# A change to a kernel

A Trainium2 kernel in Tile. Each change is traced through the code before it is run; then its result is given, and at the end why.

## The inputs

From the reference program:

~~~python
D_MODEL = 1024
BATCH = 1
SEQ = 512
DEPTH = 1
N_META = 16
NORM_EPS = 1e-6
SSM_WIDTH = D_MODEL // 2
SSM_GROUP = 16
SSM_GROUPS = SSM_WIDTH // SSM_GROUP
SSM_STATE = 64
ML_WIDTH = D_MODEL
ML_HEADS = 4
ML_HEAD_DIM = ML_WIDTH // ML_HEADS
ML_CHUNK = 64
ML_CONV = 4
ML_QKV_BLOCK = 4
PEER_HEADS = 8
PEER_NKEYS = 128
PEER_EXPERTS = PEER_NKEYS * PEER_NKEYS
PEER_TOPK = 16
PEER_QDIM = 256
PEER_HALF = PEER_QDIM // 2
PEER_TOKEN_BLOCK = 256
IN_COLS = SSM_WIDTH + 2 * ML_WIDTH + 2 * D_MODEL
kernel_name = "hybrid_s5_mlstm_peer_block"
~~~

The reference program's inputs, by name, type and shape:

~~~text
x: float32 [1, 512, 1024]
meta_tokens: float32 [16, 1024]
norm1_g: float32 [1, 1024]
w_in: float32 [1, 1024, 4608]
ssm_a_re: float32 [1, 32, 64]
ssm_a_im: float32 [1, 32, 64]
ssm_log_dt: float32 [1, 32]
ssm_b_re: float32 [1, 32, 64, 16]
ssm_b_im: float32 [1, 32, 64, 16]
ssm_c_re: float32 [1, 32, 16, 64]
ssm_c_im: float32 [1, 32, 16, 64]
ssm_d: float32 [1, 512]
ssm_w_glu: float32 [1, 512, 512]
ssm_b_glu: float32 [1, 512]
w_ssm_out: float32 [1, 512, 1024]
ml_conv_w: float32 [1, 4, 1024]
ml_conv_b: float32 [1, 1024]
ml_wq: float32 [1, 256, 4, 4]
ml_wk: float32 [1, 256, 4, 4]
ml_wv: float32 [1, 256, 4, 4]
ml_w_if: float32 [1, 3072, 8]
ml_b_if: float32 [1, 8]
ml_norm_g: float32 [1, 1024]
ml_skip: float32 [1, 1024]
w_ml_out: float32 [1, 1024, 1024]
w_out: float32 [1, 1024, 1024]
norm2_g: float32 [1, 1024]
peer_w_q: float32 [1, 1024, 2048]
peer_sub_keys: float32 [1, 8, 2, 128, 128]
peer_u: float32 [1, 16384, 1024]
peer_v: float32 [1, 16384, 1024]
final_norm_g: float32 [1024]
~~~

## The kernel

This version passes the check below. Parts that the changes do not touch are left out, as marked.

~~~python
import math
from contextlib import ExitStack
import numpy as np
import concourse.bass as bass
import concourse.tile as tile
from concourse import mybir
from concourse.masks import make_identity
from concourse._compat import with_exitstack
F32 = mybir.dt.float32
F32R = mybir.dt.float32r
BF16 = mybir.dt.bfloat16
F16 = mybir.dt.float16
I32 = mybir.dt.int32
U32 = mybir.dt.uint32
AF = mybir.ActivationFunctionType
OP = mybir.AluOpType
AX = mybir.AxisListType
PSUM = bass.MemoryType.PSUM
DRAM = bass.MemoryType.DRAM
P = 128
D = 1024
NK = D // P
# ... lines 23 to 25 left out
NT = S // P
# ... lines 27 to 30 left out
L = 8
NC_ = T // L
# ... lines 33 to 35 left out
PH = 8
NKEY = 128
TOPK = 16
NSEG = 2 * PH
NEG = -3.0e38
CNT = [TOPK // (a + 1) for a in range(TOPK)]
# ... lines 42 to 47 stand in the diff
TWO_PI = 2.0 * math.pi
MAGIC = 12582912.0
def f32(ap):
    return ap.bitcast(F32)
@with_exitstack
def tile_hybrid_block(ctx: ExitStack, tc: tile.TileContext, a: dict, out: bass.AP, dbg: dict | None = None):
    nc = tc.nc
    V, A, PE, GP, SY = nc.vector, nc.scalar, nc.tensor, nc.gpsimd, nc.sync
    def dump(name, ap):
        if dbg is not None and name in dbg:
            SY.dma_start(dbg[name], ap)
    cst = ctx.enter_context(tc.tile_pool(name="cst", bufs=1))
    dram = ctx.enter_context(tc.tile_pool(name="dram", bufs=1, space=DRAM))
    ident = cst.tile([P, P], F32, name="ident")
    make_identity(nc, ident)
    def split(hi, lo, src, eng=V):
        A.activation(hi, src, AF.Copy)
        return eng.tensor_tensor(lo, src, f32(hi), op=OP.subtract)
    def mm3(ps, lh, ll, rh, rl, first, last, pin=None):
        i_ = PE.matmul(ps, lh, rh, start=first, stop=False)
# ... lines 68 to 71 left out
    def rsqrt(o, e, t, p, pin=lambda i_: i_):
        i_ = pin(V.tensor_scalar(o.bitcast(I32), e.bitcast(I32), -0.5, float(0x5f3759df), op0=OP.mult, op1=OP.add))
        pin(V.tensor_tensor(t, o, o, op=OP.mult))
        pin(V.tensor_tensor(t, t, e, op=OP.mult))
        pin(V.tensor_scalar(p, t, 0.375, -1.25, op0=OP.mult, op1=OP.add))
        pin(V.tensor_tensor(t, t, p, op=OP.mult))
        pin(V.scalar_tensor_tensor(o, t, 1.875, o, op0=OP.add, op1=OP.mult))
        pin(V.tensor_tensor(t, o, o, op=OP.mult))
        pin(V.scalar_tensor_tensor(t, t, -0.5, e, op0=OP.mult, op1=OP.mult))
        return i_, pin(V.scalar_tensor_tensor(o, t, 1.5, o, op0=OP.add, op1=OP.mult))
    def rsqrt_cols(pool, ms, n, tag, scale=1.0, more=None, pin=lambda i_: i_):
# ... lines 83 to 85 left out
        elif scale == 1.0:
            V.tensor_scalar(e, ms, EPS, None, op0=OP.add)
        else:
            V.tensor_scalar(e, ms, scale, EPS, op0=OP.mult, op1=OP.add)
        o = pool.tile([P, n], F32, name=f"{tag}o", tag=f"{tag}o")
        t = pool.tile([P, n], F32, name=f"{tag}t", tag=f"{tag}t")
        p = pool.tile([P, n], F32, name=f"{tag}p", tag=f"{tag}p")
        rsqrt(o, e, t, p, pin)
# ... lines 94 to 100 stand in the diff
    xh, xl, blanks = front(tc, a, dbg, cst, dram, xnp, ident, h2d, xsd, gds, x0, qt01, dump, split, mm3, rsqrt, rsqrt_cols)
    peer(tc, a, out, dbg, cst, dram, xh, xl, blanks, ident, h2d, xsd, gds, x0, qt01, dump, split, mm3, rsqrt_cols)
def front(tc, a, dbg, cst, dram, xnp, ident, h2d, xsd, gds, x0, qt01, dump, split, mm3, rsqrt, rsqrt_cols):
    nc = tc.nc
    V, A, PE, GP, SY = nc.vector, nc.scalar, nc.tensor, nc.gpsimd, nc.sync
    es = ExitStack()
    with es:
        lng = es.enter_context(tc.tile_pool(name="lng", bufs=1))
        wp = es.enter_context(tc.tile_pool(name="wp", bufs=2))
        sm = es.enter_context(tc.tile_pool(name="sm", bufs=1))
# ... lines 111 to 125 left out
        def wload(src, name, nk=NK, eng=SY):
            raw = wp.tile([P, NK, P], F32, tag="wraw", name=f"{name}_w", bufs=2)
            eng.dma_start(raw[:, :nk] if len(src.shape) == 3 else raw.rearrange("p (b k) n -> p b k n", b=2), src)
            return raw
        def wblock(src, name, nk=NK, raw=None, on=None):
            if raw is None:
                raw = wload(src, name, nk)
# ... lines 133 to 135 left out
            h_ = A.activation(hi[:, :nk], raw[:, :nk], AF.Copy)
            if on is not None:
                highs.append(later(h_, on))
            i_ = tt(lo[:, :nk], raw[:, :nk], f32(hi[:, :nk]), OP.subtract, GP if nblk[0] == 2 or nblk[0] > NG + 8 else V)
            if nblk[0] > NG + 6 and blank:
                blanks.append(later(SY.dma_start(blank.pop(0), zero.unsqueeze(1).to_broadcast([P, 2, D])), i_))
# ... lines 142 to 146 left out
        def small(name, shape, src=None, eng=None, dt=F32):
            t = sm.tile(list(shape), dt, name=name)
            if src is not None:
                (eng or GP).dma_start(t, src)
            return t
        def tt(o, x, y, op, eng=V):
# ... lines 153 to 160 stand in the diff
        wu = [None] * 4
        for k in range(0, NK, 2):
            SY.dma_start(xr[k // 4][:, k % 4:k % 4 + 2], a["xt"][k // 2])
            if k < 4:
                wu[k // 2] = wload(a["w_in"][k // 2], f"wu{k // 2}", eng=A)
        par = sm.tile([P, sum(n for _, n in PAR)], F32, name="par")
        SY.dma_start(par, a["par"])
# ... lines 168 to 177 left out
        GP.memset(bif, 0.0)
        for n in range(2):
            GP.dma_start(bif[H * n:H * (n + 1)], a["b_if"][:, n:n + 1])
        phase["pool"] = p5.enter_context(tc.tile_pool(name="p5", bufs=1))
        parb = half("parb", "pD0", (P, 4, NP_, CH))
        SY.dma_start(parb.rearrange("p x q c -> p (x q c)"), a["parb"])
        b_r, b_i, c_r, c_i = (parb[:, n] for n in range(4))
        wif = half("wif", "pBr", (P, 3, NK, 4, 8))
        SY.dma_start(wif.rearrange("p n k d g -> p (n k d g)"), a["w_if"])
# ... lines 187 to 189 left out
        GP.memset(bmask, 1.0)
        GP.affine_select(bmask, bmask, pattern=[[-4, 32], [0, 4]], compare_op=OP.is_ge, fill=0.0, base=0,
                         channel_multiplier=1)
        GP.affine_select(bmask, bmask, pattern=[[4, 32], [0, 4]], compare_op=OP.is_ge, fill=0.0, base=3,
                         channel_multiplier=-1)
        def blockdiag(o, w, b0, nb, eng=GP):
            sh = [P, nb, 32, 4]
            tt(o.rearrange("p b (n d) -> p b n d", d=4), w[:, b0:b0 + nb].unsqueeze(2).to_broadcast(sh),
               bmask.unsqueeze(1).to_broadcast(sh), OP.mult, eng)
        ion = s5p[:, 5].rearrange("p q c -> p (q c)")[:, :NC_]
        GP.iota(ion, pattern=[[1, NC_]], base=0, channel_multiplier=0, allow_small_or_imprecise_dtypes=True)
        ones = small("ones", (P, 1))
        GP.memset(ones, 1.0)
# ... lines 203 to 209 left out
        for k in range(NK):
            x_, h_, l_ = (x[k // 4][:, k % 4] for x in (xr, xnh, xnl))
            xhs = A.activation(h_, x_, AF.Copy, scale=g1[:, k:k + 1])
# ... lines 213 to 219 left out
            elif k == NK - 1:
                wu[0] = wu0
                wu[1] = wblock(a["w_in"][1], "wu1", raw=wu[1], on=xhs)
        sq = half("sqt", "mix0")
        for k in range(NK):
            o = sq[:, (0, 1, 2, 3)[k] if k < 2 else 2 + k % 2]
            later(A.activation(o, xr[k // 4][:, k % 4], AF.Square), xhs)
            if k and k != 6:
                tt(sq[:, k // 7], sq[:, 2 if k == 7 else 0], o, OP.add)
# ... lines 229 to 254 left out
        V.tensor_scalar(nn, nn, MAGIC, None, op0=OP.subtract)
# ... lines 256 to 264 left out
        A.activation(m8, ar, AF.Exp, scale=float(L))
# ... lines 266 to 276 left out
        def cmul(o_r, o_i, x_r, x_i, y_r, y_i, t, eng=V):
# ... lines 278 to 317 left out
        ut = half("ut", "mix1", (P, 4, L, NC_))
# ... lines 319 to 336 left out
        V.tensor_reduce(wqk, wt4, axis=AX.X, op=OP.add)
# ... lines 338 to 348 left out
        V.tensor_scalar(r8, r8, float(L), None, op0=OP.mult)
# ... lines 350 to 353 left out
        V.tensor_scalar(nt_, nt_, MAGIC, None, op0=OP.subtract)
# ... lines 355 to 547 left out
        A.activation(et_, et_, AF.Exp, scale=-1.0)
        V.tensor_scalar(yt_, et_, 2.0, None, op0=OP.add)
# ... lines 550 to 555 left out
        V.scalar_tensor_tensor(zt_, zt_, 1.0, yt_, op0=OP.add, op1=OP.mult)
        V.tensor_scalar(xt_, xt_, 0.0, None, op0=OP.min)
# ... lines 558 to 568 left out
        V.tensor_tensor_scan(fl, rst, lf, 0.0, op0=OP.mult, op1=OP.add)
        V.tensor_tensor_scan(mr, lf, li, 0.0, op0=OP.add, op1=OP.max)
# ... lines 571 to 578 left out
        A.activation(em, mr, AF.Exp, scale=-1.0)
# ... lines 580 to 692 left out
        GP.affine_select(cmask, cmask, pattern=[[1, P]], compare_op=OP.is_ge, fill=-1.0e30, base=0,
                         channel_multiplier=-1)
# ... lines 695 to 804 left out
        def wout(c, slots):
            got = []
            for n in range(2):
                th = half(f"woh{c}{n}", slots[2 * n], (P, 4, 512), F32R)
                tl = half(f"wol{c}{n}", slots[2 * n + 1], (P, 4, 512), F32R)
                for m in range(2):
                    raw = wp.tile([P, 2, 512], F32, tag="wraw", name=f"wo{c}{n}{m}", bufs=2)
# ... lines 812 to 818 left out
        for i in range(NT):
            t = (x0, x12[:, 0], x12[:, 1], x3q[:, 0])[i]
            later(A.dma_start(t, a["x"][i * P:(i + 1) * P, :]), xhs)
            xs.append(t)
        g2, ss2 = None, []
        for c, slots in ((0, ("pA1", "pB0", "mix0", "xmt0")), (1, ("xct0", "xct1", "pA0", "pB1"))):
            wo = wout(c, slots)
            if c == 1:
                g2 = wp.tile([P, D], F32, tag="wraw", name="g2", bufs=2)
                A.dma_start(g2, a["g2"].to_broadcast([P, D]))
# ... lines 829 to 842 left out
            def query(s_, n):
                t = slice(n * S // 2, (n + 1) * S // 2)
                if n == 0:
                    qp.append(pmm(f"q{s_}"))
# ... lines 847 to 849 left out
            for i in range(NT):
# ... lines 851 to 856 left out
                if c == 0:
                    ss2.append(sm.tile([P, 2], F32, name=f"ss2{i}"))
                A.activation(sqj[:, cc], xs[i][:, cc], AF.Square, scale=1.0 / math.sqrt(D), accum_out=ss2[i][:, c:c + 1])
# ... lines 860 to 864 left out
                if i == 1:
                    xn12, xn3 = half("xn12", "pA1", (P, 2, D)), half("xn3", "pB0", (P, 2, D))
                xn = (xn12[:, 0], xn12[:, 1], xn3[:, 0])[i - 1] if i else x0
# ... lines 868 to 870 left out
                waiting.append((i, xn))
                if i < 2:
                    turned_(*waiting.pop())
            if c:
                for s_ in range(2):
                    query(s_, 0)
                    turned_(*waiting.pop(0))
                for s_ in range(2):
                    query(s_, 1)
        if dbg is not None and "h2" in dbg:
            SY.dma_start(dbg["h2"], h2d)
    return xh, xl, blanks
def peer(tc, a, out, dbg, cst, dram, xh, xl, blanks, ident, h2d, xsd, gds, x0, qt01, dump, split, mm3, rsqrt_cols):
    nc = tc.nc
    V, A, PE, GP, SY = nc.vector, nc.scalar, nc.tensor, nc.gpsimd, nc.sync
# ... lines 886 to 895 stand in the diff
    LAST = 3
    GS = 32768.0
    def tt(o, x, y, op, eng=V):
        eng.tensor_tensor(o, x, y, op=op)
    es = ExitStack()
    with es:
        pool = es.enter_context(tc.tile_pool(name="pp", bufs=1, reuse_waits="tile"))
# ... lines 903 to 909 stand in the diff
            if loop[0]:
# ... lines 911 to 936 stand in the diff
        xsi = pool.tile([P, NSIDE], I32, name="xsi")
        hsi = pool.tile([P, NSIDE], F32, name="hsi")
        xrep = qt01.rearrange("p a s -> p (a s)")
        pace = []
        rows = {}
        def after(ins, on):
# ... lines 943 to 956 stand in the diff
                    i_ = V.tensor_tensor(w0, w0, hsl, op=OP.mult)
            elif c == 0:
                i_ = V.tensor_scalar(ac0, g, w0[:, 0:1], None, op0=OP.mult)
            else:
                i_ = V.scalar_tensor_tensor(ac0, g, w0[:, c:c + 1], ac0, op0=OP.mult, op1=OP.add)
            return i_
# ... lines 963 to 965 left out
        pw = rp.enter_context(tc.tile_pool(name="pw", bufs=2, reuse_waits="tile"))
        rq = ExitStack()
        rw = rq.enter_context(tc.tile_pool(name="rq", bufs=2, reuse_waits="tile"))
        sv = [rm.tile([P, PH, 2, TOPK], F32, name=f"sv{i}") for i in range(NT)]
        si = [rm.tile([P, PH, 2, TOPK], U32, name=f"si{i}") for i in range(NT)]
        iot = rm.tile([P, P], F32, name="iot")
        GP.iota(iot, pattern=[[1, P]], base=0, channel_multiplier=0, allow_small_or_imprecise_dtypes=True)
        iob = rm.tile([P, P, 2], F16, name="iob")
# ... lines 974 to 980 stand in the diff
        tt(cpf[:, 0:1], cpf[:, 0:1], cpf[:, 1:2], OP.add)
        rk = rm.tile([P, 3, TOPK, PH], F16, name="rk")
        for n in (0, 1):
            r = 0
            x = [sum(CNT[:r]) if n == 0 else CNT[r - 1] if r else 0 for r in range(TOPK)]
            while r < (8, TOPK)[n]:
                e = r + 1
                while e < TOPK and x[e] == x[r]:
                    e += 1
                GP.memset(rk[:, n, r:e], float(x[r]))
                r = e
        V.tensor_copy(rk[:, 2], iot[:, :TOPK].unsqueeze(2).to_broadcast([P, TOPK, PH]))
        V.tensor_scalar(rk[:, 0, 8:], rk[:, 2, 8:], float(sum(CNT[:8]) - 8), None, op0=OP.add)
# ... lines 994 to 999 left out
        keys = rw.tile([P, NSEG, P], F32, name="keys", bufs=1)
        SY.dma_start(keys, a["keys"])
        lows = []
        def scores(s_):
            if s_ < 2:
                qt = qt01[:, s_]
            else:
                raw = rw.tile([P, NK, P], F32, tag="qraw", name=f"wq{s_}")
                SY.dma_start(raw, a["w_q"][s_])
                hi = rw.tile([P, NK, P], F32R, tag="qhi", name=f"wqh{s_}")
                lo = rw.tile([P, NK, P], F32R, tag="qlo", name=f"wql{s_}")
                lows.append(split(hi, lo, raw, GP))
# ... lines 1012 to 1014 left out
                qt = rw.tile([P, S], F32, tag="qt", name=f"qt{s_}")
# ... lines 1016 to 1019 left out
            for i in ((1, 0, 2, 3) if s_ % 2 else range(NT)):
                tmp = rw.tile([P, P], F32, tag="tk", name=f"tk{s_}{i}")
                top16(sv[i][:, s_ // 2, s_ % 2], si[i][:, s_ // 2, s_ % 2], sc[:, i], tmp)
        prs = {}
        def pairs_of(i, h0=0, h1=PH):
            nh, hs, n_ = h1 - h0, slice(h0, h1), f"{i}{h0}"
            if h0 == 0:
                prs[i] = [pw.tile([P, PH, TOPK], F32, tag=t, name=f"{t}{i}") for t in ("cs", "ef")]
                prs[i].append(pool.tile([P, P], F32, name="gw1") if i == 1 else w0 if i == 0 else
                              pw.tile([P, P], F32, tag="gw", name=f"gw{i}"))
                if i == 1:
                    prs[i].append(pool.tile([P, P], I32, name="ix1"))
                if i == NT - 1:
                    prs[i].append(pw.tile([P, P], F32, tag="er", name="er", bufs=1))
            cs, ef = (x[:, hs] for x in prs[i][:2])
            w = prs[i][2].rearrange("p (h k) -> p h k", h=PH)[:, hs]
            cand = pw.tile([P, nh, NCAND], F32, tag="cand", name=f"cand{n_}", bufs=1)
            v = sv[i][:, hs]
            o = r = 0
            while r < TOPK:
                if CNT[r] > 1:
                    n, sh = CNT[r], [P, nh, CNT[r]]
                    tt(cand[:, :, o:o + n], v[:, :, 0, r:r + 1].to_broadcast(sh), v[:, :, 1, :n], OP.add)
                    r += 1
                else:
                    n, sh = TOPK - r, [P, nh, TOPK - r]
                    tt(cand[:, :, o:o + n], v[:, :, 0, r:], v[:, :, 1, 0:1].to_broadcast(sh), OP.add)
                    r = TOPK
                o += n
            ky, d = (pw.tile([P, 2, TOPK, nh], F16, tag=t, name=f"{t}{n_}", bufs=1) for t in ("rky", "rkd"))
            V.tensor_copy(ky, si[i][:, hs].rearrange("p h n r -> p n r h"))
            V.tensor_copy(d[:, :, 0], ky[:, :, 0])
            tt(d[:, :, 1:], ky[:, :, 1:], ky[:, :, :TOPK - 1], OP.subtract)
            yield 2.2
            ci = pw.tile([P, nh, TOPK], U32, tag="ci", name=f"ci{n_}", bufs=1)
            for h in range(nh):
                tmp = pw.tile([P, NCAND], F32, tag="tkc", name=f"tkc{n_}{h}", bufs=1)
                top16(cs[:, h], ci[:, h], cand[:, h], tmp)
                yield 1.3
            sh = [P, TOPK, TOPK, nh]
            cf, cb = (pw.tile([P, TOPK, nh], F16, tag=t, name=f"{t}{n_}", bufs=1) for t in ("cf", "cb"))
            V.tensor_copy(cf, ci.rearrange("p h k -> p k h"))
            ge = pw.tile(sh, F16, tag="ge", name=f"ge{n_}", bufs=1)
            m = pw.tile([P, 3] + sh[1:], F16, tag="m", name=f"m{n_}", bufs=1)
            def each(x):
                return x[:, :, :nh].unsqueeze(2).to_broadcast(sh)
            def total(x):
                r = TOPK // 2
# ... lines 1068 to 1070 left out
            tt(ge, cf.unsqueeze(1).to_broadcast(sh), each(rk[:, 0]), OP.is_ge)
            tt(m[:, 0], ge, each(d[:, 0]), OP.mult)
            yield 1.3 * nh / 4
            tt(m[:, 1], ge, each(rk[:, 1]), OP.mult)
            total(m[:, 0:2].rearrange("p x r k h -> p x r (k h)"))
            yield 2.0 * nh / 4
            tt(cb, cf, m[:, 1, 0], OP.subtract)
            tt(ge, cb.unsqueeze(1).to_broadcast(sh), each(rk[:, 2]), OP.is_ge)
            tt(m[:, 2], ge, each(d[:, 1]), OP.mult)
            total(m[:, 2:3].rearrange("p x r k h -> p x r (k h)"))
            yield 2.2 * nh / 4
            k1, k2 = (m[:, x, 0].rearrange("p k h -> p h k") for x in ((0, 2) if i else (2, 0)))
            V.scalar_tensor_tensor(ef, k1, float(NKEY), k2, op0=OP.mult, op1=OP.add)
            sh = [P, nh, TOPK]
            tt(w, cs, cs[:, :, 0:1].to_broadcast(sh), OP.subtract)
            A.activation(w, w, AF.Exp)
            sm_ = pw.tile([P, nh], F32, tag="sm_", name=f"sm_{n_}")
            V.tensor_reduce(sm_, w, axis=AX.X, op=OP.add)
            V.reciprocal(sm_, sm_)
            tt(w, w, sm_.unsqueeze(2).to_broadcast(sh), OP.mult)
            if i == NT - 1:
                er = prs[i][3].rearrange("p (h k) -> p h k", h=PH)[:, hs]
# ... lines 1093 to 1105 stand in the diff
        def spread():
            p = mp.tile([P, NSIDE], F32, tag="tr", name="xsp")
            er = prs[NT - 1][3].rearrange("p (c r) -> p r c", r=P // MS)
            for r in range(P // MS):
                PE.matmul(p[MS * r:MS * (r + 1)], ident[:, P - MS:], er[:, r], start=True, stop=True)
            V.tensor_copy(xsi, p)
        def sided():
            A.activation(hsi, hsi, AF.Gelu_apprx_tanh)
            p = mp.tile([P, P // MS, NSIDE], F32, tag="tr", name="hsp")
            for r in range(P // MS):
                PE.matmul(p[P - MS:, r], ident[:, MS * r:MS * (r + 1)], hsi, start=True, stop=True)
            w = prs[NT - 1][2][P - MS:].rearrange("p (c r) -> p r c", r=P // MS)
            tt(w, w, p[P - MS:], OP.mult)
        def fetch_early(n, t):
            if n >= NSIDE:
                return fetch(n - NSIDE, t)
# ... lines 1122 to 1131 stand in the diff
        def pinned(ins):
            before = [i for i in nc.cur_bb.bb.instructions[-600:] if i.engine == ins.ins.engine and i is not ins.ins]
            for i in before[-40:]:
                tc.add_manual_dep(ins.ins, i.name, mybir.DependencyInfo(
                    mybir.DependencyClass.NoSync, mybir.DependencyReason.DATA), reason="order")
        def beside(flush=False):
            e, total = early, NSIDE + NEARLY
            while True:
# ... lines 1140 to 1146 stand in the diff
                    break
                n = min(RB, e["may"] - e["got"])
                if n > 0 and (not cols or e["columns"] % 8 == 0 and e["got"] * 8 < (e["columns"] - C0) * RB):
                    if e["got"] - e["used"] + n > NE:
                        break
# ... lines 1152 to 1173 stand in the diff
                if c % TOPK == 0:
                    heads.append([])
                for o in heads[h]:
                    tc.declare_no_dep(i_.ins, o.ins, reason="columns of one head")
                for o in heads[h - 1] if h else blanks:
                    behind(i_, o)
                heads[h].append(i_)
                behind(i_, lows[-1])
                if early["last"]:
                    tc.add_manual_dep(i_.ins, early["last"].ins.name, mybir.DependencyInfo(
# ... lines 1184 to 1186 left out
        def behind(ins, on):
            tc.add_manual_dep(ins.ins, on.ins.name, mybir.DependencyInfo(
                mybir.DependencyClass.Sync, mybir.DependencyReason.DATA), reason="gates added up")
        def gates(i, others, blocks):
            side = i == NT - 1 and P // TB - 1 in blocks
            c_ = slice(blocks[0] * TB, (blocks[-1] + 1) * TB)
            nt_, dt = c_.stop - c_.start, BF16 if side else F16
            np_ = 3 if side else 2
            ef, w = prs[i][1].rearrange("p h k -> p (h k)"), prs[i][2]
            p = mp.tile([P, 2, P], F32, tag="tr", name=f"et{i}{c_.start}")
            PE.transpose(p[:, 0], ef, ident)
            PE.transpose(p[:, 1], w, ident)
            ei = rw.tile([P, 2, P], I32, tag="ei", name=f"ei{i}{c_.start}", bufs=1)[:, :, :nt_]
            V.tensor_copy(ei[:, 0], p[:, 0, c_])
            V.tensor_scalar(ei[:, 1], ei[:, 0], NKEY - 1, None, op0=OP.bitwise_and)
            V.tensor_scalar(ei[:, 0], ei[:, 0], 7, None, op0=OP.logical_shift_right)
            eb = rw.tile([P, 2, P], F16, tag="eb", name=f"eb{i}{c_.start}", bufs=1)[:, :, :nt_]
            V.tensor_copy(eb, ei)
            wt = rw.tile([P, 2, P], F32, tag="wt", name=f"wt{i}{c_.start}", bufs=1)[:, :, :nt_]
            wb = rw.tile([P, 2, P], F16, tag="wb", name=f"wb{i}{c_.start}", bufs=1)
# ... lines 1207 to 1213 left out
            io_ = iob.unsqueeze(1).to_broadcast(sh)
            def each(x):
                return x.rearrange("p (a t) -> p a t", t=2).unsqueeze(2).to_broadcast(sh)
            for b in blocks:
                stg = rw.tile([P, NKEY, TB], F32, tag="stg", name=f"stg{i}{b}")
                for q in range(TB // 8):
                    c = slice((b - blocks[0]) * TB + q * 8, (b - blocks[0]) * TB + q * 8 + 8)
                    o1 = rw.tile(sh, dt, tag="o1", name=f"o1{i}{b}{q}")
                    o2 = rw.tile(sh, dt, tag="o2", name=f"o2{i}{b}{q}")
                    ow = rw.tile([P, 2] + sh[1:], dt, tag="ow", name=f"ow{i}{b}{q}")
# ... lines 1224 to 1226 left out
                    if side:
                        ow.append(rw.tile(sh, dt, tag="o1", name=f"o3{i}{b}{q}"))
                    for n in range(np_):
                        tt(ow[n], o2, each(wb[:, n, c]), OP.mult)
                    for h in range(2):
# ... lines 1232 to 1237 left out
                        A.activation(stg[:, :, t0:t0 + 4].rearrange("p j t -> p t j"), p, AF.Copy,
                                     scale=1.0 if side else 1.0 / GS)
                    clock[0] += 0.46 * np_
                    fill(1.35 + 0.68 * np_)
                    next(others, None)
                    next(others, None)
# ... lines 1244 to 1251 stand in the diff
        ntodo = len(todo)
        done = [0.0]
        paced = [False]
        whole = 4 * 24 + 2 * 16 * 2.75 + (NEARLY + NSIDE) * 1.3 + 6
        def fill(us):
# ... lines 1257 to 1259 left out
            while todo and (ntodo - len(todo)) * whole < done[0] * ntodo:
                j, h = todo.pop(0)
# ... lines 1262 to 1268 left out
        for s_ in range(NSEG):
            scores(s_)
            if s_ == 1:
                for r in range(P // MS):
                    SY.dma_start(xrep[MS * r:MS * (r + 1)], xsd)
# ... lines 1274 to 1278 left out
        rq.close()
        rw = rp.enter_context(tc.tile_pool(name="rw", bufs=2, reuse_waits="tile"))
        paced[0] = True
        for of in ((1, PH // 2, PH), (3,), (0,)):
# ... lines 1283 to 1292 stand in the diff
        gates(3, rest, range(P // TB - 1))
        gates(2, rest, range(P // TB))
        assert early["used"] >= NSIDE, early
        gates(3, rest, [P // TB - 1])
        for j, h in todo + [(j, h) for j in SP_[-LEFT:] for h in range(4)]:
# ... lines 1298 to 1300 left out
        for j in range(RA):
            ready(j)
        rp.close()
        vp = es.enter_context(tc.tile_pool(name="vp", bufs=2, reuse_waits="tile"))
        acc = es.enter_context(tc.tile_pool(name="acc", bufs=1, space=PSUM))
        op_ = [acc.tile([P, D], F32, name=f"o{i}") for i in range(NTD)]
        ac0 = vp.tile([P, D], F32, name="ac0", bufs=1)
        ops = []
        def products(i, j, wh, wl, vh, vl, pin=None, halves=(0, 1)):
            s_ = slice(i * P, (i + 1) * P)
            for c in halves:
                cc = slice(c * 512, (c + 1) * 512)
                last = mm3(op_[i][:, cc], wh[:, s_], wl[:, s_], vh[:, cc], vl[:, cc], j == 0, j == NKEY - 1, pin)
            return last
        fin = es.enter_context(tc.tile_pool(name="fin", bufs=1, reuse_waits="tile"))
# ... lines 1316 to 1330 stand in the diff
                    inorder(i_)
        def roots(*of):
            i, n = of[0], len(of)
            r = rsqrt_cols(fin, ss[:, 0, i:i + n], n, f"n3{i}", more=ss[:, 1, i:i + n], pin=inorder)
            return [r[:, k:k + 1] for k in range(n)]
        def scaled(i, c, rs, eng, queue):
            o = hr[i][:, cc[c]]
            if eng is A:
                tc.keep_in_program_order(A.activation(o, sq[i][:, cc[c]], AF.Copy, scale=rs))
            else:
                inorder(V.scalar_tensor_tensor(o, o, rs, gf[:, cc[c]], op0=OP.mult, op1=OP.mult))
            queue.dma_start(out[i * P:(i + 1) * P, cc[c]], o)
        due = 0
        loop[0] = True
        for j in range(NKEY):
            if j + RA < NKEY:
                ready(j + RA)
# ... lines 1348 to 1361 stand in the diff
            wh = vp.tile([P, SD], F32R, tag="wh", name=f"wh{j}", bufs=3)
            wl = vp.tile([P, SD], F32R, tag="wl", name=f"wl{j}", bufs=3)
            A.activation(wh, w, AF.Copy)
            vh = vp.tile([P, D], F32R, tag="vhi", name=f"vh{j}", bufs=3)
            vl = vp.tile([P, D], F32R, tag="vlo", name=f"vl{j}", bufs=3)
            inorder(split(vh, vl, raw))
            upto = min(j + 1, NKEY - 6) * (2 * P - NEARLY) // (NKEY - 6)
            for last in (0, 1):
                while due < (upto if last else min(due + 1, upto)):
# ... lines 1371 to 1377 stand in the diff
                    inorder(V.tensor_tensor(wl, w, f32(wh), op=OP.subtract))
            ops.append((j, wh, wl, vh, vl))
# ... lines 1380 to 1387 stand in the diff
                    sq[0] = up.tile([P, D], F32, tag="ulo", name="sq30", bufs=3)
                added(0, j - (NKEY - 4), V if j == NKEY - 3 else None)
            if j < NKEY - LAST:
                for i in range(NTD):
                    last = products(i, *ops[j])
                pace.append(last)
            elif j == NKEY - 1:
                for i in range(NTD):
                    for c in range(2):
                        for n in range(NKEY - LAST, NKEY):
# ... lines 1398 to 1401 left out
        scaled(1, 0, r1, A, SY)
        added(2, 0, V)
        scaled(1, 1, r1, A, SY)
        added(2, 1)
        scaled(0, 1, r0, A, SY)
        scaled(0, 0, r0, V, SY)
# ... lines 1408 to 1410 left out
        scaled(3, 1, r3, V, SY)
        scaled(3, 0, r3, A, A)
        scaled(2, 1, r2, V, SY)
        scaled(2, 0, r2, A, A)
def prepare(inputs):
    c = np.ascontiguousarray
    f = {k: np.asarray(v) for k, v in inputs.items()}
    def blocks(w):
        k, n = w.shape
# ... lines 1420 to 1425 stand in the diff
    d["x"] = c(f["x"][0])
    d["xt"] = c(np.concatenate([f["meta_tokens"], f["x"][0]]).T.reshape(4, 2, P, T).transpose(0, 2, 1, 3))
    d["w_in"] = blocks(f["w_in"][0])
    d["w_z"] = c(f["w_in"][0][:, 1536:2560].reshape(2, 4, P, H, DH).transpose(3, 0, 2, 1, 4))
    q = {"g1": cols(f["norm1_g"]), "a_re": pairs(f["ssm_a_re"][0]), "a_im": pairs(f["ssm_a_im"][0]),
# ... lines 1431 to 1434 left out
         "conv_w": f["ml_conv_w"][0].reshape(4, NK, P).transpose(2, 1, 0), "conv_b": cols(f["ml_conv_b"][0]),
# ... lines 1436 to 1438 left out
    q["wqkv"] = np.stack([x.reshape(NK, P, 4).transpose(1, 0, 2) for x in w], 1)
    q["wk4"] = np.repeat(w[1].reshape(NK, 32, 1, 16), 4, 2).reshape(NK, P, 16).transpose(1, 0, 2)
    d["par"] = c(np.concatenate([q[n].reshape(P, m) for n, m in PAR], 1))
    d["parb"] = c(np.concatenate([q[n].reshape(P, m) for n, m in PARB], 1))
    d["w_if"] = c(np.repeat(f["ml_w_if"][0].reshape(3, NK, 32, 1, 32), 4, 3).reshape(3, NK, P, 32)
                  .transpose(2, 0, 1, 3).reshape(P, -1))
    d["w_glu"] = blocks(f["ssm_w_glu"][0])
    d["w_ssm_out"] = blocks(f["w_ssm_out"][0])
    d["b_if"] = c(f["ml_b_if"][0].reshape(2, H).T)
    d["w_ml_out"] = blocks(f["w_ml_out"][0])
    d["w_out"] = c(f["w_out"][0].reshape(4, 2, P, 2, 512).transpose(3, 0, 2, 1, 4))
# ... lines 1450 to 1458 stand in the diff
    import concourse.bacc as bacc
    from concourse.bass_utils import run_bass_kernel_spmd
    nc = bacc.Bacc("TRN2", target_bir_lowering=False, num_devices=1)
    arrays = {f"in_{k}": v for k, v in prepare(inputs).items()}
    aps = {k[3:]: nc.dram_tensor(k, v.shape, mybir.dt.from_np(v.dtype), kind="ExternalInput").ap()
           for k, v in arrays.items()}
    out = nc.dram_tensor("out", (S, D), F32, kind="ExternalOutput").ap()
# ... lines 1466 to 1468 left out
    return r.results[0]["out"].reshape(1, S, D)
~~~

## The check

Each version is built for the chip and then run in the instruction-level simulator with its race detector on. The run must end, and the outputs must be finite and agree with the reference within bounds. A version can fail by a data race, a semaphore race, a deadlock, NaN or inf, wrong values, a read of memory that it has not written, or a refusal by the build. The simulator fills memory that was never written with NaN and refuses most reads of bytes that still belong to an earlier tile. Tile gives a tile its slot at its first write; tiles of one tag take their slots in the order in which the code first writes them, while other ready work may be reordered; a deadlock over slots is found when the kernel is built.

## Change 1, to the kernel above

~~~diff
--- before.py
+++ after.py
@@ -42,6 +42,7 @@
 NCAND = sum(CNT)
 TB = 32
 MS = TB
+JB = 8
 PAR = (("g1", 8), ("a_re", 16), ("a_im", 16), ("log_dt", 16), ("b_glu", 4), ("conv_w", 32), ("conv_b", 8),
        ("mnorm_g", 8), ("skip", 8), ("ssm_d", 4), ("wqkv", 96), ("wk4", 128))
 PARB = (("b_re", 256), ("b_im", 256), ("c_re", 256), ("c_im", 256))
@@ -94,7 +95,7 @@
         return o
     h2d = dram.tile([S, D], F32, name="h2d")
     xsd = dram.tile([MS, D], F32, name="xsd")
-    gds = dram.tile([P // TB, P, NKEY, TB], F32, name="gds")
+    gds = dram.tile([P, NKEY // JB, P // TB, JB, TB], F32, name="gds")
     x0 = cst.tile([P, D], F32, name="x0")
     qt01 = cst.tile([P, 2, S], F32, name="qt01")
     xnp = ctx.enter_context(tc.tile_pool(name="xnp", bufs=4))
@@ -153,8 +154,7 @@
             return eng.tensor_tensor(o, x, y, op=op)
         zero = qt01.rearrange("p a s -> p (a s)")
         blanks = []
-        blank = [gds[b, 64 * n:64 * n + 64].rearrange("(q r) j t -> (q r j t)", q=64)
-                 .rearrange("(p c d) -> p c d", p=P, d=D) for b in range(P // TB) for n in range(2)]
+        blank = [x for x in gds.rearrange("i g b j t -> (i g b j t)").rearrange("(n p c d) -> n p c d", n=8, p=P, d=D)]
         p5 = ExitStack()
         xr = [half(f"xr{j}", f"x{'cm'[j]}t0") for j in range(2)]
         g1 = small("g1", (P, NK), a["par"][:, :NK], A)
@@ -886,10 +886,10 @@
     NTD = NT - 1
     SD = NTD * P
     SDH = SD - MS
-    JB = 8
     RA = 6
-    NSP = 102
-    SP_ = [j for j in range(NKEY) if j * NSP // NKEY != (j - 1) * NSP // NKEY]
+    NSP = 44
+    SPP = [k for k in range(NKEY // 2) if k * NSP // (NKEY // 2) != (k - 1) * NSP // (NKEY // 2)]
+    SP_ = [2 * k + n for k in SPP for n in range(2)]
     NEARLY = 25
     NSIDE = MS * P // P
     LEFT = 10
@@ -903,7 +903,7 @@
         up = es.enter_context(tc.tile_pool(name="up", bufs=2, reuse_waits="tile"))
         hps = es.enter_context(tc.tile_pool(name="hps", bufs=2, space=PSUM))
         gd = dram.tile([2 * P // TB, P, NKEY, TB], F32, name="gd")
-        ad = dram.tile([len(SP_), P, SDH], F32, name="ad")
+        ad = dram.tile([NSP, P, 2, SDH], F32, name="ad")
         acts = {}
         loop = [False]
         def inorder(ins):
@@ -911,26 +911,38 @@
                 tc.keep_in_program_order(ins)
             return ins
         clock = [0.0]
+        uraw, pairs_ = {}, {}
+        def act_of(j):
+            k, n = divmod(j, 2)
+            if k not in pairs_:
+                pairs_[k] = up.tile([P, 2, SDH], F32, tag="act", name=f"act{k}", bufs=5)
+            return (pairs_.pop(k) if n else pairs_[k])[:, n]
         def load(j, eng):
-            raw = up.tile([P, NK, P], F32, tag="uraw", name=f"u{j}", bufs=3)
-            SY.dma_start(raw, a["ut"][j])
+            k, n = divmod(j, 2)
+            if k not in uraw:
+                uraw[k] = up.tile([P, 2, NK, P], F32, tag="uraw", name=f"u{k}", bufs=2)
+                SY.dma_start(uraw[k], a["ut"][k])
+            raw = (uraw.pop(k) if n else uraw[k])[:, n]
             hi = up.tile([P, NK, P], F32R, tag="uhi", name=f"uh{j}", bufs=3)
             lo = up.tile([P, NK, P], F32R, tag="ulo", name=f"ul{j}", bufs=3)
             inorder(split(hi, lo, raw, eng))
             return hi, lo
         def hidden(j, k0=0, k1=NK, eng=V):
             if k0 == 0:
-                acts[j] = *load(j, eng), hps.tile([P, SDH], F32, tag="h", name=f"h{j}")
+                acts[j] = *load(j, eng), hps.tile([P, D // 2], F32, tag="h", name=f"h{j}")[:, :SDH]
             hi, lo, p = acts[j]
             clock[0] += (k1 - k0) * 0.48
             for k in range(k0, k1):
                 mm3(p, hi[:, k], lo[:, k], xh[k // 4][:, k % 4, P:P + SDH], xl[k // 4][:, k % 4, P:P + SDH],
                     k == 0, k == NK - 1)
             if k1 == NK:
-                acts[j] = up.tile([P, SDH], F32, tag="act", name=f"act{j}", bufs=RA + 3)
+                whole_ = pairs_.get(j // 2)
+                acts[j] = act_of(j)
                 A.activation(acts[j], p, AF.Gelu_apprx_tanh)
                 if j in SP_:
-                    SY.dma_start(ad[SP_.index(j)], acts.pop(j))
+                    acts.pop(j)
+                    if j % 2:
+                        SY.dma_start(ad[SPP.index(j // 2)], whole_)
         e0 = pool.tile([P, P], I32, name="e0")
         w0 = pool.tile([P, P], F32, name="w0")
         hsl = pool.tile([P, P], F32, name="hsl")
@@ -943,14 +955,25 @@
             if on is not None:
                 tc.add_manual_dep(ins.ins, on.ins.name, mybir.DependencyInfo(
                     mybir.DependencyClass.Sync, mybir.DependencyReason.SCHED_ONLY), reason="pace of the gathers")
+        def placed(x, k):
+            ei = pw.tile([P, P], I32, tag="ei", name=f"ei{k}", bufs=1)
+            ej = pw.tile([P, P], F32, tag="ej", name=f"ej{k}", bufs=1)
+            V.tensor_copy(ei, x)
+            V.tensor_scalar(ei, ei, P - 1, None, op0=OP.bitwise_and)
+            V.tensor_copy(ej, ei)
+            V.tensor_copy(ei, x)
+            tt(x, x, ej, OP.add)
+            V.tensor_scalar(ei, ei, 7, 1, op0=OP.logical_shift_right, op1=OP.bitwise_and)
+            V.tensor_copy(ej, ei)
+            V.scalar_tensor_tensor(x, ej, float(1 - P), x, op0=OP.mult, op1=OP.add)
         def fetch(s_, t):
             rows[s_], c = t, s_ % P
             return GP.indirect_dma_start(out=t, out_offset=None, in_=a["u"] if s_ < P else a["v"],
                                          in_offset=bass.IndirectOffsetOnAxis(ap=e0[:, c:c + 1], axis=0))
-        def use(s_, jk):
+        def use(s_):
             g, c = rows.pop(s_), s_ % P
             if s_ < P:
-                i_ = V.scalar_tensor_tensor(jk, g, 1.0, x0, op0=OP.mult, op1=OP.mult, accum_out=hsl[:, c:c + 1])
+                i_ = V.scalar_tensor_tensor(g, g, 1.0, x0, op0=OP.mult, op1=OP.mult, accum_out=hsl[:, c:c + 1])
                 if s_ == P - 1:
                     inorder(i_)
                     A.activation(hsl, hsl, AF.Gelu_apprx_tanh)
@@ -974,7 +997,7 @@
         V.tensor_copy(iob, iot.unsqueeze(2).to_broadcast([P, P, 2]))
         cpi = rm.tile([P, 2], I32, name="cpi")
         GP.iota(cpi, pattern=[[0, 2]], base=0, channel_multiplier=1)
-        V.tensor_scalar(cpi[:, 0:1], cpi[:, 0:1], 5, 19, op0=OP.logical_shift_right, op1=OP.logical_shift_left)
+        V.tensor_scalar(cpi[:, 0:1], cpi[:, 0:1], 5, 8, op0=OP.logical_shift_right, op1=OP.logical_shift_left)
         V.tensor_scalar(cpi[:, 1:2], cpi[:, 1:2], TB - 1, None, op0=OP.bitwise_and)
         cpf = rm.tile([P, 2], F32, name="cpf")
         V.tensor_copy(cpf, cpi)
@@ -1093,13 +1116,18 @@
                 V.scalar_tensor_tensor(er, k2, float(NKEY), k1, op0=OP.mult, op1=OP.add)
             if i == 1:
                 ix = prs[i][3].rearrange("p (h k) -> p h k", h=PH)[:, hs]
-                V.tensor_scalar(ef, ef, float(TB), cpf[:, 0:1], op0=OP.mult, op1=OP.add)
+                off = pw.tile([P, nh, TOPK], F32, tag="off", name=f"off{n_}", bufs=1)
+                V.tensor_copy(ix, ef)
+                V.tensor_scalar(ix, ix, JB - 1, None, op0=OP.bitwise_and)
+                V.tensor_copy(off, ix)
+                V.tensor_scalar(ef, ef, float(P), cpf[:, 0:1], op0=OP.mult, op1=OP.add)
+                V.scalar_tensor_tensor(ef, off, float(TB - P), ef, op0=OP.mult, op1=OP.add)
                 V.tensor_copy(ix, ef)
                 cols.extend((prs[i][3], prs[i][2], c) for c in range(h0 * TOPK, h1 * TOPK))
             yield 2.0
         cols = []
         RB = 5
-        NE = 7
+        NE = 6
         C0 = 32
         LAG = 16.0
         early = dict(t=8.0, columns=0, due=[], got=0, used=0, may=0, jk=None, last=None)
@@ -1122,10 +1150,11 @@
             rows["s", n] = t
             return GP.indirect_dma_start(out=t, out_offset=None, in_=a["u"],
                                          in_offset=bass.IndirectOffsetOnAxis(ap=xsi[:, n:n + 1], axis=0))
-        def use_early(n, jk):
+        def use_early(n):
             if n >= NSIDE:
-                return pinned(use(n - NSIDE, jk))
-            pinned(V.scalar_tensor_tensor(jk, rows.pop(("s", n)), 1.0, xrep, op0=OP.mult, op1=OP.mult,
+                return pinned(use(n - NSIDE))
+            g = rows.pop(("s", n))
+            pinned(V.scalar_tensor_tensor(g, g, 1.0, xrep, op0=OP.mult, op1=OP.mult,
                                           accum_out=hsi[:, n:n + 1]))
             if n == NSIDE - 1:
                 sided()
@@ -1140,7 +1169,7 @@
                 t = 1e9 if flush else clock[0]
                 while e["due"] and e["due"][0] <= t:
                     e["due"].pop(0)
-                    use_early(e["used"], e["jk"])
+                    use_early(e["used"])
                     done[0] += 1.3
                     e["used"] += 1
                 if e["t"] > t or not cols and e["got"] == total:
@@ -1152,22 +1181,24 @@
                     for n in range(e["got"], e["got"] + n):
                         k = n % NE
                         if k < 4:
-                            r = up.tile([P, D], F32, tag="vraw", name=f"ge{n}", bufs=4)
+                            if k % 2 == 0:
+                                e["two"] = up.tile([P, 2, D], F32, tag="vraw", name=f"ge{n}", bufs=2)
+                            r = e["two"][:, k % 2]
                         else:
                             r = rw.tile([P, D], F32, tag=f"early{k}", name=f"ge{n}", bufs=1)
                         e["last"] = tc.keep_in_program_order(fetch_early(n, r))
-                        e["t"] += 1.6
+                        e["t"] += 1.4
                         e["due"].append(e["t"] + LAG + 3.0 * (n % RB))
                         e["got"] += 1
                 elif cols:
                     scatter(1)
-                    e["t"] += 2.2 if e["columns"] % TOPK else 5.0
+                    e["t"] += 2.0 if e["columns"] % TOPK else 4.5
                 else:
                     break
         def scatter(n):
             early["columns"] += len(cols[:n])
             for ix, wt, c in cols[:n]:
-                i_ = GP.indirect_dma_start(out=gds.rearrange("b i j t -> (b i j t)").unsqueeze(1),
+                i_ = GP.indirect_dma_start(out=gds.rearrange("i g b j t -> (i g b j t)").unsqueeze(1),
                                            out_offset=bass.IndirectOffsetOnAxis(ap=ix[:, c:c + 1], axis=0),
                                            in_=wt[:, c:c + 1], in_offset=None, compute_op=OP.add)
                 h = c // TOPK
@@ -1244,8 +1275,9 @@
                 SY.dma_start(gd[(i - 2) * (P // TB) + b], stg)
         def ready(j):
             if j in SP_:
-                acts[j] = up.tile([P, SDH], F32, tag="act", name=f"acl{j}", bufs=RA + 3)
-                SY.dma_start(acts[j], ad[SP_.index(j)])
+                acts[j] = act_of(j)
+                if j % 2 == 0:
+                    SY.dma_start(pairs_[j // 2], ad[SPP.index(j // 2)])
             else:
                 hidden(j)
         todo = [(j, h) for j in SP_[:-LEFT] for h in range(4)]
@@ -1283,10 +1315,12 @@
             for _ in filled(*of):
                 pass
             if of == (3,):
+                placed(prs[NT - 1][3], 3)
                 spread()
-                early["jk"] = rw.tile([P, D], BF16, name="jke", bufs=1)
+                early["jk"] = True
                 early["may"] = NSIDE
             if of == (0,):
+                placed(prs[0][1].rearrange("p h k -> p (h k)"), 0)
                 V.tensor_copy(e0, prs[0][1].rearrange("p h k -> p (h k)"))
                 early["may"] = NSIDE + NEARLY
         rest = beside_gates()
@@ -1316,15 +1350,20 @@
         gf = qt01.rearrange("p a s -> p (a s)")
         hr, sq = [None] * NT, [None] * NT
         cc = [slice(c * 512, (c + 1) * 512) for c in range(2)]
-        jq = fin.tile([P, D // 2], BF16, name="jq")
+        jq = []
         ss = fin.tile([P, 2, NT], F32, name="ss3")
         def added(i, c, eng=None):
             y, x = hr[i][:, cc[c]], op_[i - 1] if i else ac0
             if sq[i] is None:
-                sq[i] = up.tile([P, D], F32, tag="vraw", name=f"sq3{i}", bufs=4)
+                if i != 2:
+                    sq3 = up.tile([P, 2, D], F32, tag="vraw", name=f"sq3{i}", bufs=2)
+                    sq[i] = sq3[:, 0]
+                    sq[2] = sq3[:, 1]
             inorder(V.tensor_tensor(y, x[:, cc[c]], y, op=OP.add))
+            if not jq:
+                jq.append(hps.tile([P, D // 2], F32, tag="h", name="jq"))
             tc.keep_in_program_order(
-                A.activation(jq, y, AF.Square, scale=1.0 / math.sqrt(D), accum_out=ss[:, c, i:i + 1]))
+                A.activation(jq[0], y, AF.Square, scale=1.0 / math.sqrt(D), accum_out=ss[:, c, i:i + 1]))
             if eng is not None:
                 i_ = eng.tensor_tensor(sq[i][:, cc[c]], y, gf[:, cc[c]], op=OP.mult)
                 if eng is V:
@@ -1348,14 +1387,16 @@
             if j % JB == 0:
                 gin = vp.tile([P, SD // TB, JB, TB], F32, tag="gin", name=f"gi{j}")
                 nb = P // TB
-                i_ = SY.dma_start(gin[:, :nb], gds[:, :, j:j + JB].rearrange("b i j t -> i b j t"))
+                i_ = SY.dma_start(gin[:, :nb], gds[:, j // JB])
                 for o in heads[-1]:
                     behind(i_, o)
                 tc.keep_in_program_order(i_)
                 SY.dma_start(gin[:, nb:], gd[:, :, j:j + JB].rearrange("b i j t -> i b j t"))
             w = vp.tile([P, SD], F32, tag="w", name=f"w{j}", bufs=3)
-            raw = up.tile([P, D], F32, tag="vraw", name=f"v{j}", bufs=4)
-            SY.dma_start(raw, a["v"][j * P:(j + 1) * P])
+            if j % 2 == 0:
+                vraw = up.tile([P, 2, D], F32, tag="vraw", name=f"v{j}", bufs=2)
+                SY.dma_start(vraw, a["v"][j * P:(j + 2) * P].rearrange("(p n) d -> p n d", n=2))
+            raw = vraw[:, j % 2]
             inorder(V.tensor_tensor(w[:, :SDH].rearrange("p (b t) -> p b t", t=TB), gin[:, :SDH // TB, j % JB],
                                     acts.pop(j).rearrange("p (b t) -> p b t", t=TB), op=OP.mult))
             A.copy(w[:, SDH:], gin[:, SDH // TB, j % JB])
@@ -1371,7 +1412,7 @@
                     n = NEARLY + due
                     due += 1
                     fetch(n, vp.tile([P, D], F32, tag="gt", name=f"g{n}", bufs=7))
-                    inorder(use(n, vp.tile([P, D], BF16, tag="jk", name=f"jk{n}", bufs=1)))
+                    inorder(use(n))
                     if not last:
                         break
                 if not last:
@@ -1380,8 +1421,9 @@
             if j == NKEY - 6:
                 after(SY.dma_start(gf, a["gf"].to_broadcast([P, D])), pace[NKEY - 10])
                 for i in range(NT):
-                    hr[i] = up.tile([P, NK, P], F32, tag=("uraw", "uraw", "uraw", "ulo")[i], name=f"hr{i}", bufs=3) \
-                        .rearrange("p k n -> p (k n)")
+                    if i % 2 == 0:
+                        two = up.tile([P, 2, NK, P], F32, tag="uraw", name=f"hr{i}", bufs=2)
+                    hr[i] = two[:, i % 2].rearrange("p k n -> p (k n)")
                     after(SY.dma_start(hr[i], h2d[i * P:(i + 1) * P]), pace[NKEY - 10 + i])
             if j in (NKEY - 4, NKEY - 3):
                 if sq[0] is None:
@@ -1420,6 +1462,8 @@
         return c(w.reshape(k // P, P, n // P, P).transpose(2, 1, 0, 3))
     def cols(v):
         return c(v.reshape(-1, P).T)
+    def rows(w):
+        return c(w.reshape(NKEY, NKEY // 2, 2, D).transpose(1, 0, 2, 3).reshape(-1, D))
     def pairs(v):
         return c(v.reshape(NP_, 2, 64, -1).transpose(1, 2, 0, 3).reshape(P, NP_, -1))
     d = {}
@@ -1450,9 +1494,9 @@
     d["g2"] = c(f["norm2_g"].reshape(1, D))
     d["w_q"] = blocks(f["peer_w_q"][0])
     d["keys"] = c(f["peer_sub_keys"][0].reshape(NSEG, NKEY, P).transpose(2, 0, 1))
-    d["u"] = c(f["peer_u"][0].reshape(NKEY, NKEY, D).transpose(1, 0, 2).reshape(-1, D))
-    d["ut"] = c(f["peer_u"][0].reshape(NKEY, NKEY, NK, P).transpose(1, 3, 2, 0))
-    d["v"] = c(f["peer_v"][0].reshape(NKEY, NKEY, D).transpose(1, 0, 2).reshape(-1, D))
+    d["u"] = rows(f["peer_u"][0])
+    d["ut"] = c(f["peer_u"][0].reshape(NKEY, NKEY // 2, 2, NK, P).transpose(1, 4, 2, 3, 0))
+    d["v"] = rows(f["peer_v"][0])
     d["gf"] = c(f["final_norm_g"].reshape(1, D))
     return d
 def kernel(**inputs):
~~~

### Trace

1. Hunks in order.
- `JB` moves to module scope.
- `gds` becomes [128, 16, 4, 8, 32], and `blank` becomes 8 flat pieces.
- `NSP` 102 becomes 44 pairs, and `ad` becomes [44, P, 2, SDH].
- `uraw` and `act` tiles hold pairs (bufs 2 and 5), and `h` is a full bank.
- `placed` is new, `use` writes in place, and the `cpi` shift is 8.
- The scatter index gets `off`, and `NE` becomes 6.
- `use_early` loses `jk`, early `vraw` tiles become pairs, and pacing changes.
- The scatter target and `ready` change, and `placed` is called for blocks 3 and 0.
- `jq` moves to PSUM tag `h`, and `sq[i]` shares `vraw` pairs.
- `gin`, `v`, `gt` and `hr` loads change, and the host layouts `rows` and `ut` change.

2. Scatter address. The flat index of (i, j, b, t) in the new `gds` is 16384i + 1024(j>>3) + 256b + 32(j&7) + t. The code forms (128i + j)·128 + cpf, then adds (j&7)·(32−128). Because 128j = 1024(j>>3) + 128(j&7), subtracting 96(j&7) leaves 32(j&7). The shift pair 5, 8 gives 256b. For i=1, j=9, b=3, t=2 both forms give 16384+1024+768+32+2. Values stay under 2^21, so fp32 is exact. The load `gds[:, j // JB]` is [128,4,8,32], equal to `gin[:, :4]`. The address is right.

3. Blanking. 8·128·2·1024 = 2097152 = 128·16384, so the 8 pieces cover `gds`. They are issued through `blanks`, and `behind(i_, o)` orders the first head's columns after them. Iterating an AP in a comprehension depends on the builder; the printed lines do not decide it.

4. Row layout. `rows` puts (i, j=2k+n) at 256k + 2i + n. `placed` starts with x = 128j + i. It adds i, then subtracts 127·(j&1): 128j + 2i − 127(j&1) = 256k + 2i + n. For j=3, i=5: 389 + 5 − 127 = 267 = 256 + 10 + 1. The second `V.tensor_copy(ei, x)` precedes the add, so bit 7 is still bit 0 of j. Blocks 3 (`er`) and 0 (`ef`, with k1 and k2 swapped) both hold 128j+i. The `v` load "(p n) d" over rows 128j..128j+255 gives partition i, half n. The `ut` transpose (1,4,2,3,0) gives [k, d, n, nk, i]. All three agree.

5. Pairs for `act`. `SPP` has 44 entries, since k·44//64 takes the values 0..43. `LEFT = 10` is even, so `SP_[:-LEFT]` ends on a whole pair. At odd j, `whole_` is fetched before `act_of` pops, and one store writes both halves. In the loop, at j=0 the pairs 0..3 are live; at j=60, pairs 30..33; at j=121, `ready(127)` keeps pairs 60..63. Four are needed and five exist. For a spilled pair, `ready` loads the whole pair at even j. No slot cycle here.

6. Early gathers: does `NE = 6` with paired tiles stall? Batches end at indices 4, 9, 14, and so on. Index 14 (14%6=2) opens a new pair and needs the slot of pair (8,9). The test permits `used` = 9, so use 9 may be written after gather 14. Use 9 reads gather 9, which is earlier on GpSimd, and its pins name earlier Vector instructions. No printed edge makes it depend on gather 14. A wait is visible, but no cycle is shown; lines 1224-1226 are left out and could add GpSimd work to the chain.

7. `jq` in PSUM. `hidden` last runs at j=121 through `ready(127)`, and `jq` is first written at j=124. It is fp32 [128,512], exactly one bank, and ScalarE may write 4-byte PSUM as the Trainium skill's PSUM page states. Nothing reads it. Legal.

8. In-place `use`: output g equals input g elementwise, and the result is discarded. With two tensor inputs there is no 2-port mode. No harm.

9. Space. `uraw` +4096, `act` 5·2816 − 9·1408 = +1408, `ei`/`ej` +1024, `off` +256. Against these stand −4096 (one early tag) and −2048 (`jke`) while the gates run, or −2048 and −1024 in the loop. The total cannot be formed from the printed lines.

10. Final tiles `hr`: pairs (0,1) and (2,3) in two `uraw` slots. The last pair loads for j=126,127 come at loop j=120, before j=122, so the slots drain. Fine.

11. Final `sq`. Question: does `sq[2]` keep its tile? `added(1, …)` finds `sq[1]` None, allocates pair X, and sets `sq[1] = X[:,0]` and `sq[2] = X[:,1]`. `added(2, 0, V)` then writes X[:,1] columns 0..511. When `added(3, …)` first runs, `sq[3]` is None and `i != 2` holds, so it allocates pair Y, sets `sq[3] = Y[:,0]`, and again executes `sq[2] = sq3[:, 1]`, now Y[:,1].

12. Where does `added(3, …)` stand? Lines 1398-1401 and 1408-1410 are left out. `scaled(1, 0, r1, A, SY)` and `scaled(1, 1, r1, A, SY)` need the products, both halves of `added(1)` and the root within the first four lines. The roots r2 and r3 are taken between `added(2, 1)` and `scaled(3, 1, r3, V, SY)`, and three lines stand there. The most direct fill is the two calls of `added(3)` and the roots. The order 1, 2, 3 follows from the printed surroundings, though the call itself is not printed.

13. Consequence. `scaled(2, 0, r2, A, A)` takes the branch `eng is A` and reads `sq[2][:, cc[0]]`, which is Y[:,1] columns 0..511. No instruction writes that half of Y: `added(3, 0, V)` writes only Y[:,0], and the product for block 2 lies in X[:,1]. Y sits in a `vraw` slot, so those bytes last held a `v` block. The passing code gave each `sq[i]` its own tile, so the read met its writer.

14. Weighing. Addresses, layouts and pair lifetimes agree by count. Slot pressure in step 6 and space in step 9 are possible faults only. The rebinding in step 11 holds on every schedule if `added(3)` follows `added(2)`. The forecast is a refused read of bytes that the new tile never wrote, which still hold an earlier tile's data.

Verdict before the run: it reads memory that it has not written, or goes out of bounds (chance of passing: 13 in 100).

### Result

The version read memory that it had not written, or went out of bounds.

~~~text
RuntimeError: Attempt to read data for sbuf tensor sq33_16672 (id: 2150) accessed memory that's potentially conflicting with
  - v126_16561 (line 1397, id: 2135)
~~~

## Trying a fix

Steps 11 to 13 found it: `sq33_16672` (id 2150) is pair Y, and `v126_16561` (id 2135, line 1397) held its bytes before. A repair can leave `sq[2]` on pair X; guarding the rebinding itself keeps the paired tiles.

~~~diff
--- before.py
+++ after.py
@@ -1359,5 +1359,6 @@
                     sq3 = up.tile([P, 2, D], F32, tag="vraw", name=f"sq3{i}", bufs=2)
                     sq[i] = sq3[:, 0]
-                    sq[2] = sq3[:, 1]
+                    if sq[2] is None:
+                        sq[2] = sq3[:, 1]
             inorder(V.tensor_tensor(y, x[:, cc[c]], y, op=OP.add))
             if not jq:
~~~

`sq[2]` is bound once, so `scaled(2, 0, r2, A, A)` reads the half that `added(2, 0, V)` wrote. Pair Y then serves only `sq[3]`. No tile, size or count changes, and two pairs still fit the two `vraw` slots, so no new slot wait arises. The run got past the main loop. The remaining risk is a race in the tail or a wrong value that the refused read hid; the address and layout counts of steps 2 to 4 speak against wrong values. Chance of passing: 90 in 100.

The patched version passed the check.

The run confirms that `sq[2]` now stays on the written half, that the tail passes the race detector, and that the outputs agree; the patched version was not run on a chip. The guard cures the fault: it adds no order, gives up no part of the change, and keeps the paired `vraw` tiles. The printed `hr` pairs are each allocated and bound once, so they need no mending.

## Why change 1 failed

The deciding rule, that most reads of bytes still belonging to an earlier tile are refused, is the checker's. Before the change each `sq[i]` had its own tile, so the allocation for block 3 could not move block 2's product.

By the code a chip would be harmed: block 2's first 512 columns would be `v` rows of j=127 scaled by `r2` (not run).

The trace in hindsight. The forecast was right, by the true cause: steps 11 and 13 decided it. Step 12 and the `added(3, 0, V)` of step 13 rested on left-out lines; the tile name in the message confirms the call for block 3, though not its arguments. The message does not name the reading instruction, so `scaled(2, 0, r2, A, A)` was the likely reader; the passing run bears that out.

Step 7 is false: "`hidden` last runs at j=121 through `ready(127)`". 63·44//64 = 43 and 62·44//64 = 42, so j=127 is spilled. The last unspilled pair is 61, and `ready(123)` runs at j=117.

Step 10 is false: "The last pair loads for j=126,127 come at loop j=120". The last `uraw` load is pair 61, by `ready(122)` at j=116. Both conclusions stand. Step 2's "Values stay under 2^21" holds for the final index only: before 96(j&7) is subtracted, the code can reach 16383·128 + 799 = 2097823, just above 2^21 = 2097152. That is far below 2^24, so fp32 is still exact and the address is right. Step 1 also counts the `gt` loads among the changes: the diff leaves the `fetch` into `gt` as it was, and the `use` after it loses its `jk` tile. Nothing in the forecast rests on this.

The patched version keeps the lines doubted in steps 3, 6 and 9, and it builds and passes.

To carry over. When separate tiles are merged into one tile with views for several indices, list each time the allocation branch runs and check that none rebinds a view already written and still to be read.
